# A change to a kernel

A Trainium2 kernel in raw Bass. Each change is traced through the code before it is run; then its result is given, and at the end why.

## The inputs

From the reference program:

~~~python
D_MODEL = 1024
BATCH = 1
SEQ = 512
DEPTH = 2
DEC_BATCH = 1
DEC_SEQ = 512
PAST_LEN = 128
N_MEM = 256
MEM_HEADS = 4
MEM_HEAD_DIM = 128
MEM_WIDTH = MEM_HEADS * MEM_HEAD_DIM
MLA_HEADS = 8
MLA_Q_RANK = 384
MLA_KV_RANK = 256
MLA_NOPE = 128
MLA_ROPE = 64
MLA_V = 128
MLA_QK = MLA_NOPE + MLA_ROPE
ROPE_THETA = 10000.0
SWA_HEADS = 16
SWA_KV_HEADS = 2
SWA_HEAD_DIM = 64
SWA_GROUP = SWA_HEADS // SWA_KV_HEADS
WINDOW = 128
BLOCK = 128
MIX_WIDTH = 1024
BRANCH_WIDTH = MIX_WIDTH + MEM_WIDTH
EPS = 1e-6
NEG = -1e30
N_A = (DEPTH + 1) // 2
N_B = DEPTH // 2
IN_A = MLA_Q_RANK + MLA_KV_RANK + MLA_ROPE + MEM_WIDTH + BRANCH_WIDTH
SPLIT_A = (MLA_Q_RANK, MLA_Q_RANK + MLA_KV_RANK, MLA_Q_RANK + MLA_KV_RANK + MLA_ROPE,
           MLA_Q_RANK + MLA_KV_RANK + MLA_ROPE + MEM_WIDTH)
SWA_Q_W = SWA_HEADS * SWA_HEAD_DIM
SWA_KV_W = SWA_KV_HEADS * SWA_HEAD_DIM
IN_B = SWA_Q_W + 2 * SWA_KV_W + MEM_WIDTH + BRANCH_WIDTH
kernel_name = 'hybrid_mla_swa_memory_encoder'
def setup_inputs(seed: int = 0) -> dict:
    key = jax.random.key(seed)
    ks = jax.random.split(key, 24)
    f32 = jnp.float32
    def nrm(k, shape, scale):
        return jax.random.normal(k, shape, f32) * scale
    def gain(k, shape):
        return 1.0 + 0.02 * jax.random.normal(k, shape, f32)
    return {
        'x_prompt': nrm(ks[0], (BATCH, SEQ, D_MODEL), 1.0),
        'x_sample': nrm(ks[1], (DEC_BATCH, DEC_SEQ, D_MODEL), 1.0),
        'mem_prompt': nrm(ks[2], (BATCH, N_MEM, D_MODEL), 1.0),
        'mem_sample': nrm(ks[3], (DEC_BATCH, N_MEM, D_MODEL), 1.0),
        'norm_in': gain(ks[4], (DEPTH, D_MODEL)),
        'w_out': nrm(ks[5], (DEPTH, BRANCH_WIDTH, D_MODEL), BRANCH_WIDTH ** -0.5),
        'mem_norm': gain(ks[6], (DEPTH, D_MODEL)),
        'w_mem_kv': nrm(ks[7], (DEPTH, D_MODEL, 2 * MEM_WIDTH), D_MODEL ** -0.5),
        'mem_q_norm': gain(ks[8], (DEPTH, MEM_HEAD_DIM)),
        'mem_k_norm': gain(ks[9], (DEPTH, MEM_HEAD_DIM)),
        'a_w_in': nrm(ks[10], (N_A, D_MODEL, IN_A), D_MODEL ** -0.5),
        'a_q_a_norm': gain(ks[11], (N_A, MLA_Q_RANK)),
        'a_w_q_b': nrm(ks[12], (N_A, MLA_Q_RANK, MLA_HEADS * MLA_QK), MLA_Q_RANK ** -0.5),
        'a_kv_a_norm': gain(ks[13], (N_A, MLA_KV_RANK)),
        'a_w_kv_b': nrm(ks[14], (N_A, MLA_KV_RANK, MLA_HEADS * (MLA_NOPE + MLA_V)), MLA_KV_RANK ** -0.5),
        'a_q_norm': gain(ks[15], (N_A, MLA_QK)),
        'a_k_norm': gain(ks[16], (N_A, MLA_QK)),
        'b_w_in': nrm(ks[17], (N_B, D_MODEL, IN_B), D_MODEL ** -0.5),
        'b_q_norm': gain(ks[18], (N_B, SWA_HEAD_DIM)),
        'b_k_norm': gain(ks[19], (N_B, SWA_HEAD_DIM)),
        'b_sink': nrm(ks[20], (N_B, SWA_HEADS), 0.5),
    }
def setup_inputs(seed=0):
    import zlib
    import numpy as np
    out = dict(_drawn_inputs(seed))
    spreads = {}
    factors = {'norm_in': 8.0,
     'mem_norm': 8.0,
     'mem_q_norm': 8.0,
     'mem_k_norm': 8.0,
     'a_q_a_norm': 8.0,
     'a_kv_a_norm': 8.0,
     'a_q_norm': 8.0,
     'a_k_norm': 8.0,
     'b_q_norm': 8.0,
     'b_k_norm': 8.0,
     'b_sink': 8.0}
    for name, (base, spread) in spreads.items():
        noise = np.random.default_rng([zlib.crc32(name.encode()), seed]).standard_normal(out[name].shape)
        drawn = base * np.exp(spread * noise) if base else spread * noise
        out[name] = __import__('jax').numpy.asarray(drawn.astype(out[name].dtype))
    for name, factor in factors.items():
        out[name] = (out[name] * factor).astype(out[name].dtype)
    return out
~~~

## The kernel

This version passes the check below. Parts that the changes do not touch are left out, as marked.

~~~python
import numpy as np
import concourse.bass as bass
from concourse import mybir
from concourse.alu_op_type import AluOpType as ALU
from contextlib import ExitStack
fp32 = mybir.dt.float32
fp32r = mybir.dt.float32r
ACT = mybir.ActivationFunctionType
AX = mybir.AxisListType.X
P = 128
GROUPS = 2
LAYERS = 2 * GROUPS
T = 512
NT = T // P
# ... lines 15 to 20 left out
QR, KVR, RO = 384, 256, 64
HA, NOPE, VD = 8, 128, 128
QK = NOPE + RO
# ... lines 24 to 27 left out
CH = 512
EPS = 1e-6
PAIRS = HA // 2
GAINS = ["in0", "in1", "mem0", "mem1", "mq0", "mq1", "mk0", "mk1", "qa", "kva", "qn", "kn", "bq", "bk"]
GAIN_W = [KD, KD, KD, KD, 1, 1, 1, 1, QR // P, KVR // P, 1, 1, 1, 1]
GAIN_AT = {n: sum(GAIN_W[:i]) for i, n in enumerate(GAINS)}
NGAIN = sum(GAIN_W)
# ... lines 35 to 50 left out
def plan():
    uses, tiles, chunks, steps = {}, [], {}, []
    order, held, nth = list(range(BANKS)), set(), [0] * BANKS
    def take(names, hold=False):
        for name in names:
            b = next(b for b in order if b not in held)
            order.remove(b)
            order.append(b)
            if hold:
                held.add(b)
            nth[b] += 1
            uses[name] = (b, nth[b])
# ... lines 63 to 65 left out
    def chunk(names, tensor, idx, ks, c0, width, lo="dve"):
# ... lines 67 to 95 left out
    for L in range(LAYERS):
        l = L % 2
        name = "ab"[l]
        if L == 0:
            take([("memT", L, j) for j in range(KD // 2)])
        chunk([("memV", L, j) for j in range(NM)], "mem", l, range(KD), MW, MW, MEM_LO)
        take([("xT", L, k) for k in range(KD)])
# ... lines 103 to 105 left out
        take([("memKT", L, j) for j in range(MH // 2)])
        stream = narrow(L, "gates")
        take([("mqT", L, 0), ("mqT", L, 1)])
        fill(stream, FILL["mem_q"])
        take([("mS", L, 0, j) for j in range(2)])
        fill(stream, FILL["mem_first"])
        for m in range(MH):
            if m + 1 < MH:
                take([("mS", L, m + 1, j) for j in range(2)])
            fill(stream, FILL["mem_s"])
            take([("mPT", L, m, kt) for kt in range(NM)])
            if m + 2 < MH:
                take([("mqT", L, m + 2)])
            fill(stream, FILL["mem_pt"])
            take([("mO", L, m)])
        held.clear()
        if l == 0:
            chunk(tokens("ckv", L), name, 0, range(KD), QR, KVR + RO)
# ... lines 124 to 126 left out
            take([("cT", L, j) for j in range(5)])
            fill(stream, FILL["a_first_q"])
            def a_proj(p, what):
                tensor, rows, width = ("qb", QR // P, 2 * QK) if what == "aQ" else ("kvb", KVR // P, CH)
                chunk(tokens(what, L, p), tensor, 0, range(rows), p * width, width)
            a_proj(0, "aQ")
# ... lines 133 to 139 stand in the diff
            for p in range(PAIRS):
                fill(stream, FILL["a_t"] if p > 0 else 0)
                take(tokens("aS", L, 2 * p))
                fill(stream, FILL["a_s0"])
# ... lines 144 to 146 left out
                take(tokens("aPT", L, 2 * p))
                fill(stream, FILL["a_pt0"])
                take(tokens("aS", L, 2 * p + 1))
                fill(stream, FILL["a_s1"])
                take([("aO", L, 2 * p)])
                if p + 1 < PAIRS:
                    a_proj(p + 1, "aKV")
                fill(stream, FILL["a_kv"])
# ... lines 155 to 161 stand in the diff
        else:
            chunk(tokens("bKV", L), name, 0, range(KD), 2 * CH, 2 * KVB * HD)
            chunk(tokens("bQ", L), name, 0, range(KD), 0, CH)
            stream = narrow(L, "late")
            fill(stream, FILL["b_q"])
            take([("bqT", L, 0), ("bkT", L, 0)])
            fill(stream, FILL["b_t"])
            take([("bS", L, 0, s) for s in range(len(SHARED))] + [("bqT", L, 1)])
            fill(stream, FILL["b_first"])
            take([("bS", L, 1, s) for s in range(len(SHARED))])
            fill(stream, FILL["b_second"])
            take([("bPT", L, 0, s) for s in range(len(SHARED))])
            for h in range(HB):
                if h == B_BARE + 1:
                    stream = narrow(L, "parts")
                if h + 2 < HB:
                    take([("bS", L, h + 2, s) for s in range(len(SHARED))])
                if h % 2 == 0 and h + 4 < HB:
                    take([("bqT", L, h // 2 + 2)])
                if h + 3 == HB // 2:
                    take([("bkT", L, 1)])
# ... lines 183 to 185 left out
                take([("bO", L, h)])
                fill(stream, WINDOW_FILL[h][1])
                if h + 1 < HB:
                    take([("bPT", L, h + 1, s) for s in range(len(SHARED))])
            held.clear()
        for c in range(2):
            chunk(tokens("out", L, c), "out", l, OUT_ROWS[l][c], c * CH, CH)
            if c == 0 and L + 1 < LAYERS:
                take([("memT", L + 1, j) for j in range(KD // 2)])
# ... lines 195 to 208 left out
def window(i):
    return max(0, i - 1), min(NT - 1, i + 1)
def span(i):
    return (window(i)[1] - window(i)[0] + 1) * P
PB = [[1280 * a + sum((window(j)[1] - window(j)[0] + 1) * P for j in range(i)) for i in range(NT)] for a in range(2)]
def trunk_kernel(nc, x, mem, w_a, w_b, w_out, w_mem, w_qb, w_kvb, gains, rope_gq, rope_gk, sink, cos, sin,
# ... lines 215 to 217 left out
    with ctx:
# ... lines 219 to 238 left out
        krT, _ = place("krT", [P, 2, 2, CH], fp32r)
        qT, o_qT = place("qT", [P, 3, 2, CH], fp32r)
# ... lines 241 to 245 left out
        q_st, o_q = place("q_st", [P, NT, 2 * QK], fp32)
        k_st, o_k = place("k_st", [P, NT, 2 * QK], fp32)
# ... lines 248 to 258 left out
        gcol, _ = place("gcol", [P, NGAIN], fp32)
# ... lines 260 to 284 left out
        with ExitStack() as turn, ExitStack() as block_end:
# ... lines 286 to 327 left out
            def bank(use):
                return psum[USES[use][0]]
# ... lines 330 to 335 left out
            def full(use):
                return bank_full[USES[use][0]], USES[use][1]
# ... lines 338 to 346 left out
            def vacant(use):
                return bank_read[USES[use][0]], USES[use][1] - 1
            def tile_free(n):
                return full(TILES[n][6]) if TILES[n][6] is not None else (w_used, sum(t[6] is None for t in TILES[:n + 1]))
# ... lines 351 to 356 stand in the diff
            @block.sync
            def _(sp):
                count = Counts()
                def load_mem(L):
                    if L % 2 == 1:
                        sp.wait_ge(*full(("aS", L - 1, HA - 1, NT - 1)))
                        for h in range(2):
                            sp.dma_start(bias[:, h, :], alibi[h]).then_inc(bias_in[h], 16)
                    elif L > 0:
                        sp.wait_ge(*full(("bS", L - 1, HB - 1, len(SHARED) - 1)))
# ... lines 367 to 371 left out
                def load_weights(lo, hi):
                    for n in range(lo, hi):
# ... lines 374 to 399 left out
            def _(act):
# ... lines 401 to 409 left out
                def hi(use, out, in_, gain=None, first=True):
                    if first:
                        act.wait_ge(*full(use))
                    act.activation(out, in_, ACT.Copy, scale=1.0 if gain is None else gain).then_inc(hi_done, 1)
                def square(use, in_, n):
                    act.wait_ge(*full(use))
# ... lines 416 to 421 left out
                def row_squares(rows, i):
                    if count("ssx") > 1:
                        act.wait_ge(ssx_ready, count.n["ssx"] - 1)
                    act.activation(sq_rows, rows[:, i, :], ACT.Square, accum_out=ss_x[:, i:i + 1]).then_inc(ssx_ready, 1)
# ... lines 426 to 429 left out
                def tanh(L, j):
                    act.wait_ge(*full(("gate", L, j)))
# ... lines 432 to 469 left out
                for L in range(LAYERS):
# ... lines 471 to 517 left out
                    for m in range(MH):
# ... lines 519 to 521 left out
                        for kt in range(NM):
                            hi(("mPT", L, m, kt), probT[:, 0, 2 * (m % 2) + kt, :], bank(("mPT", L, m, kt))[:])
# ... lines 524 to 528 left out
                    if l == 0:
                        w_hi_to(FIRST["cq", L, NT - 1] + SPLIT)
                        for i in range(NT):
                            square(("ckv", L, i), bank(("ckv", L, i))[:, 0:KVR + RO], KVR + RO)
# ... lines 533 to 536 left out
                        for j in range(5):
                            a = GAIN_AT["qa"] + j
                            hi(("cT", L, j), cT[:, j, 0, :], bank(("cT", L, j))[:], gcol[:, a:a + 1])
# ... lines 540 to 545 left out
                        def a_kv(p):
                            w_hi_to(CHUNKS["aKV", L, p, NT - 1][-1] + SPLIT)
                            for i in range(NT):
                                use = ("aKV", L, p, i)
                                kv = bank(use)[:].rearrange("p (h c) -> p h c", h=2)
                                square(use, kv[:, :, 0:NOPE], 2 * NOPE)
                                hi(use, vbuf[p % 2][:, 0, i, :].rearrange("p (h c) -> p h c", h=2), kv[:, :, NOPE:], first=False)
                            w_hi_to(CHUNKS["aKV", L, p, NT - 1][-1] + SPLIT + 1)
                        def a_t(p):
                            gq, gk = (gcol[:, GAIN_AT[n]:GAIN_AT[n] + 1] for n in ("qn", "kn"))
                            for j in range(2):
# ... lines 557 to 566 stand in the diff
                                act.wait_ge(max_ready, max_count(L, 2 * MH + NT * h + i + 1))
                                exp_tile(use, bank(use)[:], probS[:, i, :], h % 2, i)
                        def a_pt(h):
                            for k in range(NT):
                                hi(("aPT", L, h, k), probT[:, 0, k, :], bank(("aPT", L, h, k))[:])
# ... lines 572 to 605 left out
                    else:
                        w_hi_to(FIRST["bQ", L, NT - 1] + SPLIT)
                        for i in range(NT):
                            use = ("bKV", L, i)
                            square(use, bank(use)[:, 0:KVB * HD], KVB * HD)
                            hi(use, v0[:, 0, i, :].rearrange("p (c a d) -> p c a d", c=KVB, a=2),
                               bank(use)[:, KVB * HD:2 * KVB * HD].rearrange("p (c d) -> p c d", c=KVB).unsqueeze(2)
                               .to_broadcast([P, KVB, 2, HD]), first=False)
                        w_hi_to(FIRST["bQ2", L, 0, 1] + SPLIT)
# ... lines 615 to 626 stand in the diff
                                hi(("bPT", L, h, s), windowT[h % 2][:, 0, part], bank(("bPT", L, h, s))[:, 0:part.stop - part.start])
                        def b_exp(h):
                            act.wait_ge(max_ready, max_count(L, 2 * MH + h + 1))
                            if h + 2 < HB:
                                act.dma_start(bias[:, h % 2, :], alibi[h + 2]).then_inc(bias_in[h % 2], 16)
                            act.activation(esink[:, h % 2, :], nmax[:, h % 2, :], ACT.Exp, bias=sinks[:, h:h + 1]).then_inc(esink_ready, 1)
                            for s, blocks in enumerate(SHARED):
                                for i in blocks:
                                    n, c = span(i), SHARED_AT[i][1]
                                    exp_tile(("bS", L, h, s), bank(("bS", L, h, s))[:, c:c + n],
                                             prob[:, PB[h % 2][i]:PB[h % 2][i] + n], h % 2, i, last=i == blocks[-1])
# ... lines 638 to 674 left out
            def _(dve):
# ... lines 676 to 687 left out
                def lo(use, out, in_, hi_part, gain=None, last=True, ahead=0):
                    dve.wait_ge(hi_done, count("hi") + ahead)
                    hi_part = hi_part.bitcast(fp32)
                    if gain is None:
                        ins = dve.tensor_tensor(out, in_, hi_part, ALU.subtract)
                    else:
                        ins = dve.scalar_tensor_tensor(out=out, in0=in_, scalar=gain, in1=hi_part, op0=ALU.mult, op1=ALU.subtract)
                    if last:
                        ins.then_inc(read(use)[0], 1)
# ... lines 697 to 718 left out
                def row_norm(rows, i):
                    dve.wait_ge(rrx_ready, count("rrx"))
                    dve.tensor_scalar(xn[i], rows[:, i, :], rr_x[:, i:i + 1], None, ALU.mult).then_inc(xn_ready, 1)
# ... lines 722 to 726 left out
                def gated(use, j, rows=slice(0, P)):
                    dve.wait_ge(*full(use))
                    dve.scalar_tensor_tensor(out=gate[rows, j, :], in0=bank(use)[rows, :], scalar=0.5,
                                                          in1=gate[rows, j, :], op0=ALU.mult, op1=ALU.mult).then_inc(read(use)[0], 1)
# ... lines 731 to 744 left out
                def residual(L, q, b):
                    c, xs = PARTS[L % 2][q][0], xs_of[:, L // 2]
                    use = ("part", L, q, b)
                    dve.wait_ge(*full(use))
# ... lines 749 to 766 left out
                def normalise(uses, par, tiles):
                    link(over_sum(uses, par))
                    for i, t in enumerate(tiles):
                        dve.tensor_scalar(t, t, rinv[:, par, i:i + 1], None, ALU.mult).then_inc(p_ready, 1)
                def memory_rows(L):
# ... lines 772 to 777 left out
                    for j in range(KD // 2):
                        use = ("memT", L, j)
                        for s in range(2):
                            k = 2 * j + s
# ... lines 782 to 788 stand in the diff
                    dve.tensor_scalar(a, a, float(width) ** -0.5, None, ALU.mult).then_inc(gains_ready, 1)
                dve.wait_ge(gains_ready, 3)
                for L in range(LAYERS):
                    l, G = L % 2, L // 2
# ... lines 793 to 801 left out
                    for j in range(NM):
                        use = ("memV", L, j)
                        lo(use, v0[:, 1, 2 * j:2 * j + 2, :], bank(use)[:].rearrange("p (a b) -> p a b", a=2),
                           v0[:, 0, 2 * j:2 * j + 2, :])
                    for k in range(KD):
                        use = ("xT", L, k)
                        lo(use, actT[:, KD + k, :], bank(use)[:], actT[:, k, :],
                           gcol[:, GAIN_AT[f"in{l}"] + k:GAIN_AT[f"in{l}"] + k + 1])
# ... lines 810 to 822 left out
                    for j in range(MH // 2):
                        use = ("memKT", L, j)
                        lo(use, kT[:, 1, j, :], bank(use)[:], kT[:, 0, j, :], gcol[:, GAIN_AT[f"mk{l}"]:GAIN_AT[f"mk{l}"] + 1])
# ... lines 826 to 828 left out
                    def mem_max(m):
                        for j in range(2):
                            use = ("mS", L, m, j)
                            dve.wait_ge(*full(use))
# ... lines 833 to 856 left out
                    if l == 0:
# ... lines 858 to 864 left out
                        for i in range(NT):
                            dve.tensor_copy(kr_raw[:, i, :], bank(("ckv", L, i))[:, KVR:KVR + RO]).then_inc(kr_in, 1)
# ... lines 867 to 878 left out
                        def a_q(p):
# ... lines 880 to 885 left out
                            for i in range(NT):
                                use = ("aQ", L, p, i)
                                q = bank(use)[:, 0:2 * QK].rearrange("p (h d) -> p h d", h=2)
                                scale_heads(use, rope_in[:, i, :, :], q[:, :, NOPE:], rr[:, 2 * i:2 * i + 2], last=False)
                                scale_heads(use, q_st[:, i, 0:2 * NOPE].rearrange("p (h d) -> p h d", h=2), q[:, :, 0:NOPE],
                                            rr[:, 2 * i:2 * i + 2])
                        def a_kv(p):
                            w_lo_to(CHUNKS["aKV", L, p, NT - 1][-1] + SPLIT)
                            for i in range(NT):
                                use = ("aKV", L, p, i)
                                sums(2 * NOPE, 2, ss[:, 2 * i:2 * i + 2])
                                kv = bank(use)[:].rearrange("p (h c) -> p h c", h=2)
                                v = vbuf[p % 2]
                                lo(use, v[:, 1, i, :].rearrange("p (h c) -> p h c", h=2), kv[:, :, NOPE:],
                                   v[:, 0, i, :].rearrange("p (h c) -> p h c", h=2), last=False)
                            dve.wait_ge(sq_read, count.n["sq"])
                            sv = ss[:, 0:2 * NT].rearrange("p (t h) -> p t h", h=2)
                            dve.tensor_tensor(sv, sv, ss_kr[:].unsqueeze(2).to_broadcast([P, NT, 2]), ALU.add).then_inc(ss_ready, 1)
                            w_lo_to(CHUNKS["aKV", L, p, NT - 1][-1] + SPLIT + 1)
                            wait_rr()
                            for i in range(NT):
                                use = ("aKV", L, p, i)
                                kv = bank(use)[:].rearrange("p (h c) -> p h c", h=2)
                                scale_heads(use, k_st[:, i, 0:2 * NOPE].rearrange("p (h d) -> p h d", h=2), kv[:, :, 0:NOPE],
                                            rr[:, 2 * i:2 * i + 2])
                        def a_t(p):
                            gq, gk = (gcol[:, GAIN_AT[n]:GAIN_AT[n] + 1] for n in ("qn", "kn"))
                            for j in range(2):
# ... lines 914 to 923 stand in the diff
                                dve.wait_ge(*full(use))
                                dve.tensor_reduce(nmax[:, h % 2, i:i + 1], bank(use)[:], AX, ALU.max, negate=True).then_inc(max_ready, 1)
                        def a_p(h):
                            normalise([("aS", L, h, i) for i in range(NT)], h % 2, [probS[:, i, :] for i in range(NT)])
                        def a_pt(h):
                            for k in range(NT):
                                lo(("aPT", L, h, k), probT[:, 1, k, :], bank(("aPT", L, h, k))[:], probT[:, 0, k, :])
# ... lines 931 to 965 left out
                    else:
                        w_lo_to(FIRST["bQ", L, NT - 1] + SPLIT)
                        for i in range(NT):
                            sums(KVB * HD, KVB, ss[:, i * KVB:(i + 1) * KVB])
                            use = ("bKV", L, i)
                            lo(use, v0[:, 1, i, :].rearrange("p (c a d) -> p c a d", c=KVB, a=2),
                               bank(use)[:, KVB * HD:2 * KVB * HD].rearrange("p (c d) -> p c d", c=KVB).unsqueeze(2)
                               .to_broadcast([P, KVB, 2, HD]),
                               v0[:, 0, i, :].rearrange("p (c a d) -> p c a d", c=KVB, a=2), last=False)
                        w_lo_to(FIRST["bQ", L, NT - 1] + SPLIT + 1)
                        wait_rr()
                        for i in range(NT):
                            for a in range(2):
                                scale_heads(("bKV", L, i), ks_b[:, i, :, a, :],
                                            bank(("bKV", L, i))[:, 0:KVB * HD].rearrange("p (c d) -> p c d", c=KVB),
                                            rr[:, i * KVB:(i + 1) * KVB], last=a == 1)
                        after = FIRST["bQ2", L, 0, 1] + SPLIT
                        w_lo_to(after)
                        norm([("bQ", L, i) for i in range(NT)], CH, CH // HD,
# ... lines 985 to 997 stand in the diff
                                part = slice(SHARED_FROM[s], SHARED_FROM[s + 1])
                                lo(("bPT", L, h, s), windowT[h % 2][:, 1, part], bank(("bPT", L, h, s))[:, 0:part.stop - part.start],
                                   windowT[h % 2][:, 0, part])
                        def b_max(h):
                            dve.wait_ge(bias_in[h % 2], 16 * (HB // 2 * G + h // 2 + 1))
                            for s, blocks in enumerate(SHARED):
                                dve.wait_ge(*full(("bS", L, h, s)))
                                for i in blocks:
                                    scores = bank(("bS", L, h, s))[:, SHARED_AT[i][1]:SHARED_AT[i][1] + span(i)]
                                    c0 = (window(i)[0] - i + 1) * P
                                    ins = dve.tensor_tensor_reduce(out=scores, in0=scores, in1=bias[:, h % 2, c0:c0 + span(i)],
# ... lines 1009 to 1048 left out
                    for c in range(2):
# ... lines 1050 to 1053 left out
                        for i in range(NT):
                            use = ("out", L, c, i)
                            dve.wait_ge(*full(use))
# ... lines 1057 to 1061 left out
            def _(pool):
# ... lines 1063 to 1079 left out
                def rows(tiles):
# ... lines 1081 to 1091 left out
                def rotate(out, src, a, shape):
                    H = RO // 2
# ... lines 1094 to 1097 left out
                    first = (slice(None),) * (len(shape) - 1) + (slice(0, H),)
# ... lines 1099 to 1103 left out
                def probabilities(tiles, par):
                    pool.wait_ge(rinv_ready, count("rinv"))
                    for i, t in enumerate(tiles):
                        pool.tensor_tensor(t, t, rinv[:, par, i:i + 1].to_broadcast(list(t.shape)), ALU.mult).then_inc(p_pool, 1)
                pool.wait_ge(mhalf_set, 1)
                for L in range(LAYERS):
# ... lines 1110 to 1118 left out
                    if L == 0:
                        H = RO // 2
# ... lines 1121 to 1139 left out
                    if l == 0:
# ... lines 1141 to 1149 left out
                        def a_kv(p):
# ... lines 1151 to 1154 left out
                            nc.gpsimd.tensor_tensor(
                                dst, kr[:].unsqueeze(2).to_broadcast(shape),
                                rr[:, 0:2 * NT].rearrange("p (t h) -> p t h", h=2).unsqueeze(3).to_broadcast(shape), ALU.mult).then_inc(k_rope, 1)
# ... lines 1158 to 1169 left out
                    else:
                        def b_p(h):
                            tiles = []
                            for i in range(NT):
                                n = (window(i)[1] - window(i)[0] + 1) * P
                                tiles.append(prob[:, PB[h % 2][i]:PB[h % 2][i] + n])
                            probabilities(tiles, h % 2)
                        def late_scale(c, b):
# ... lines 1178 to 1184 left out
                            for s in range(2):
                                v = q[:, s, :].rearrange("p (h d) -> p h d", d=HD)
                                rs = r[:, s * NARROW // HD:(s + 1) * NARROW // HD]
                                pool.tensor_tensor(v, v, rs.unsqueeze(2).to_broadcast([P, NARROW // HD, HD]), ALU.mult).then_inc(late_q, 1)
# ... lines 1189 to 1202 left out
            def _(pe):
                count = Counts()
                def mm3(out, lhs, rhs, start, stop, skip=False):
# ... lines 1206 to 1211 stand in the diff
                        width = TILES[n][4]
                        pe.wait_ge(*tile_split(n))
                        w = (w_hi[:, n % SPLIT, 0:width], w_lo_t[:, n % SPLIT, 0:width])
                        for j, use in enumerate(uses):
                            if k == 0:
                                pe.wait_ge(*vacant(use))
                            lhs, rhs = operands(k, j, w)
                            ins = mm3(outs(use), lhs, rhs, k == 0, k == rows - 1)
                            if k == rows - 1:
                                ins.then_inc(full(use)[0], 1)
                        if k < rows - 1:
                            ins.then_inc(w_used, 1)
                def cols(w, j):
                    return tuple(x[:, j * P:(j + 1) * P] for x in w)
                def hT(k, i=None):
                    s = slice(0, T) if i is None else slice(i * P, (i + 1) * P)
# ... lines 1228 to 1233 left out
                def transposes(use, blocks, last=True, n=P):
                    for c, src in enumerate(blocks):
                        ins = nc.tensor.transpose(bank(use)[:, c * P:(c + 1) * P], src, ident[:])
                    if last:
                        ins.then_inc(full(use)[0], 1)
                def fill(n):
                    for _ in range(n):
# ... lines 1241 to 1245 left out
                        for b, use in enumerate(names):
                            if is_first:
                                pe.wait_ge(*vacant(use))
# ... lines 1249 to 1254 left out
                            else:
                                for s in range(2):
                                    rows = slice((2 * b + s) * P, (2 * b + s + 1) * P)
                                    ins = mm3(bank(use)[:, s * NARROW:(s + 1) * NARROW], (actT[:, k, rows], brlo[:, k, rows]),
                                              w, is_first and s == 0, is_last and s == 1, skip=True)
                            if is_last:
                                ins.then_inc(full(use)[0], 1)
                        if not is_last:
                            ins.then_inc(w_used, 1)
                def memory_rows(L):
                    for j in range(KD // 2):
                        pe.wait_ge(*vacant(("memT", L, j)))
                    for i in range(NM):
                        pe.wait_ge(xn_ready, count("xn"))
                        for k in range(KD):
# ... lines 1270 to 1272 left out
                            if i == NM - 1 and k % 2 == 1:
                                ins.then_inc(full(use)[0], 1)
                pe.wait_ge(first_in, 32)
                for L in range(LAYERS):
# ... lines 1277 to 1285 left out
                    for features in (range(KD - NM), range(KD - NM, KD)):
                        for i in range(NT):
                            if features[0] == 0:
                                pe.wait_ge(xn_ready, count("xn"))
                            for k in features:
                                use = ("xT", L, k)
                                if i == 0:
                                    pe.wait_ge(*vacant(use))
                                ins = nc.tensor.transpose(bank(use)[:, i * P:(i + 1) * P], xn[i][:, k * P:(k + 1) * P], ident[:])
                                if i == NT - 1:
                                    ins.then_inc(full(use)[0], 1)
# ... lines 1297 to 1303 left out
                    for j in range(MH // 2):
                        use = ("memKT", L, j)
                        pe.wait_ge(*vacant(use))
                        transposes(use, [k_mem_st[:, t, (2 * j + s) * MD:(2 * j + s + 1) * MD] for s in range(2) for t in range(NM)])
                    def mem_q(m):
                        pe.wait_ge(*vacant(("mqT", L, m)))
# ... lines 1310 to 1312 left out
                    def mem_s(m):
                        pe.wait_ge(*read(("mqT", L, m)))
                        pe.wait_ge(*read(("memKT", L, m // 2)))
                        for j in range(2):
                            use = ("mS", L, m, j)
                            pe.wait_ge(*vacant(use))
# ... lines 1319 to 1323 left out
                            ins.then_inc(full(use)[0], 1)
                    def mem_pv(m):
                        pe.wait_ge(p_pool, pool_count(L, NT * (m + 1)))
                        for kt in range(NM):
                            use = ("mPT", L, m, kt)
                            pe.wait_ge(*vacant(use))
# ... lines 1330 to 1335 left out
                        pe.wait_ge(*vacant(use))
                        for j in range(NM):
                            pe.wait_ge(*read(("memV", L, j)))
                        for kt in range(NM):
                            pe.wait_ge(*read(("mPT", L, m, kt)))
                            ins = mm3(bank(use)[:],
                                      tuple(v0[:, a, 2 * kt + m // 2, (m % 2) * MD:(m % 2 + 1) * MD] for a in range(2)),
                                      tuple(probT[:, a, 2 * (m % 2) + kt, :] for a in range(2)), kt == 0, kt == NM - 1)
                        ins.then_inc(full(use)[0], 1)
# ... lines 1345 to 1354 left out
                    if l == 0:
                        tok_chunk([("ckv", L, i) for i in range(NT)], KVR + RO)
# ... lines 1357 to 1361 left out
                        for j in range(5):
                            pe.wait_ge(*vacant(("cT", L, j)))
                            transposes(("cT", L, j), [c_st[:, i, j * P:(j + 1) * P] for i in range(NT)])
                        fill(FILL["a_first_q"])
                        def a_proj(p, what):
                            j0, rows, width = (0, QR // P, 2 * QK) if what == "aQ" else (QR // P, KVR // P, CH)
                            for j in range(rows):
                                pe.wait_ge(*read(("cT", L, j0 + j)))
                            project([(what, L, p, i) for i in range(NT)], rows,
                                    lambda k, i, w: (tuple(cT[:, j0 + k, a, i * P:(i + 1) * P] for a in range(2)), w),
                                    lambda use: bank(use)[:, 0:width])
                        def a_t(p):
                            for i in range(NT):
                                pe.wait_ge(*read(("aQ", L, p, i)))
# ... lines 1376 to 1395 stand in the diff
                                use = ("aPT", L, h, k)
                                pe.wait_ge(*vacant(use))
                                transposes(use, [probS[:, i, k * P:(k + 1) * P] for i in range(NT)])
                        def a_o(h):
                            use = ("aO", L, h)
                            pe.wait_ge(*vacant(use))
                            v = vbuf[(h // 2) % 2]
                            for k in range(NT):
                                pe.wait_ge(*read(("aPT", L, h, k)))
                                ins = mm3(bank(use)[:], tuple(v[:, a, k, (h % 2) * VD:(h % 2 + 1) * VD] for a in range(2)),
                                          tuple(probT[:, a, k, :] for a in range(2)), k == 0, k == NT - 1)
                            ins.then_inc(full(use)[0], 1)
# ... lines 1408 to 1436 left out
                    else:
                        tok_chunk([("bKV", L, i) for i in range(NT)], 2 * KVB * HD)
                        tok_chunk([("bQ", L, i) for i in range(NT)], CH)
                        def b_q(j):
# ... lines 1441 to 1445 left out
                            pe.wait_ge(*vacant(("bqT", L, j)))
                            transposes(("bqT", L, j), [qs_b[:, i, j * P:(j + 1) * P] for i in range(NT)])
                        def b_k(c):
                            for i in range(NT):
                                pe.wait_ge(*read(("bKV", L, i)))
                            pe.wait_ge(*vacant(("bkT", L, c)))
                            transposes(("bkT", L, c), [ks_b[:, i, c, :, :].rearrange("p a d -> p (a d)") for i in range(NT)])
                        def b_s(h):
                            pe.wait_ge(*read(("bqT", L, h // 2)))
                            pe.wait_ge(*read(("bkT", L, h // (HB // KVB))))
                            for s, blocks in enumerate(SHARED):
                                use = ("bS", L, h, s)
# ... lines 1458 to 1467 stand in the diff
                                use = ("bPT", L, h, s)
                                pe.wait_ge(*vacant(use))
                                parts = []
                                for k in blocks:
                                    for i in range(window(k)[0], window(k)[1] + 1):
                                        a = PB[h % 2][i] + (k - window(i)[0]) * P
# ... lines 1474 to 1476 left out
                        def b_o(h):
                            use = ("bO", L, h)
                            pe.wait_ge(*vacant(use))
                            c = h // (HB // KVB)
                            order = [k for blocks in SHARED for k in blocks]
                            for k in order:
                                lo_q, hi_q = window(k)
                                s, col = SHARED_AT[k]
                                pe.wait_ge(*read(("bPT", L, h, s)))
                                ins = mm3(bank(use)[:, lo_q * P:(hi_q + 1) * P],
                                          tuple(v0[:, a, k, c * P:(c + 1) * P] for a in range(2)),
                                          tuple(windowT[h % 2][:, a, SHARED_FROM[s] + col:SHARED_FROM[s] + col + span(k)]
                                                for a in range(2)), k == order[0], k == order[-1], skip=True)
                            ins.then_inc(full(use)[0], 1)
# ... lines 1491 to 1558 left out
~~~

## The check

Each version is built for the chip and then run in the instruction-level simulator with its race detector on. The run must end, and the outputs must be finite and agree with the reference within bounds. A version can fail by a data race, a semaphore race, a deadlock, NaN or inf, wrong values, a read of memory that it has not written, or a refusal by the build. The simulator fills memory that was never written with NaN and refuses most reads of bytes that still belong to an earlier tile.

## Change 1, to the kernel above

~~~diff
--- before.py
+++ after.py
@@ -133,7 +133,7 @@
             fill(stream, FILL["a_first_kv"])
             a_proj(0, "aKV")
             fill(stream, FILL["a_first_t"])
-            take([("aT", L, 0, j) for j in range(6)])
+            take([("aT", L, 0, j) for j in range(7)])
             fill(stream, FILL["a_gates"])
             held.clear()
             stream = narrow(L, "parts")
@@ -155,7 +155,7 @@
                 take(tokens("aPT", L, 2 * p + 1))
                 fill(stream, FILL["a_pt1"])
                 if p + 1 < PAIRS:
-                    take([("aT", L, p + 1, j) for j in range(6)])
+                    take([("aT", L, p + 1, j) for j in range(7)])
                 take([("aO", L, 2 * p + 1)])
             fill(stream, FILL["a_last"])
             held.clear()
@@ -351,6 +351,8 @@
             def tile_split(n):
                 eng = TILES[n][5]
                 return w_lo_dve if eng == "dve" else w_lo_pool, sum(t[5] == eng for t in TILES[:n + 1])
+            def half(a):
+                return slice(64 * a, 64 * a + 64)
             def late_heads(c, b):
                 return qs_b[:, 2 * b:2 * b + 2, CH + c * NARROW:CH + (c + 1) * NARROW]
             block = block_end.enter_context(nc.Block())
@@ -557,10 +559,10 @@
                                 hi(("aT", L, p, j), qT[:, j, 0, :], bank(("aT", L, p, j))[:], gq)
                             for j in range(2):
                                 hi(("aT", L, p, 2 + j), kT[:, 0, j, :], bank(("aT", L, p, 2 + j))[:], gk)
-                            hi(("aT", L, p, 4), qT[:, 2, 0, :], bank(("aT", L, p, 4))[:])
                             for j in range(2):
-                                hi(("aT", L, p, 5), krT[64 * j:64 * j + 64, 0, j, :],
-                                   bank(("aT", L, p, 5))[64 * j:64 * j + 64, :], first=j == 0)
+                                hi(("aT", L, p, 4), qT[half(j), 2, j, :], bank(("aT", L, p, 4))[half(j), :], first=j == 0)
+                            for j in range(2):
+                                hi(("aT", L, p, 5 + j), krT[:, 0, j, :], bank(("aT", L, p, 5 + j))[:])
                         def a_exp(h):
                             for i in range(NT):
                                 use = ("aS", L, h, i)
@@ -615,12 +617,11 @@
                         for i in range(NT):
                             square(("bQ", L, i), bank(("bQ", L, i))[:], CH)
                         def b_q(j):
-                            hi(("bqT", L, j), qT[:, j % 3, 0, :], bank(("bqT", L, j))[:], gcol[:, GAIN_AT["bq"]:GAIN_AT["bq"] + 1])
+                            for a in range(2):
+                                hi(("bqT", L, j), qT[half(a), j % 3, a, :], bank(("bqT", L, j))[half(a), :],
+                                   gcol[half(a), GAIN_AT["bq"]:GAIN_AT["bq"] + 1], first=a == 0)
                         def b_k(c):
-                            for a in range(2):
-                                rows = slice(64 * a, 64 * a + 64)
-                                hi(("bkT", L, c), krT[rows, 0, a, :], bank(("bkT", L, c))[rows, :],
-                                   gcol[rows, GAIN_AT["bk"]:GAIN_AT["bk"] + 1], first=a == 0)
+                            hi(("bkT", L, c), krT[:, 0, 0, :], bank(("bkT", L, c))[:], gcol[:, GAIN_AT["bk"]:GAIN_AT["bk"] + 1])
                         def b_pt(h):
                             for s in range(len(SHARED)):
                                 part = slice(SHARED_FROM[s], SHARED_FROM[s + 1])
@@ -782,7 +783,6 @@
                             lo(use, memT[:, 1, k, :], bank(use)[:, s * NMEM:(s + 1) * NMEM], memT[:, 0, k, :],
                                gcol[:, GAIN_AT[f"mem{L % 2}"] + k:GAIN_AT[f"mem{L % 2}"] + k + 1], last=s == 1, ahead=1 - s)
                 dve.memset(mhalf[:], -0.5).then_inc(mhalf_set, 1)
-                dve.memset(krT[:].bitcast(fp32), 0.0)
                 dve.wait_ge(first_in, 32)
                 for n, columns, width in (("mq0", 2, MD), ("qn", 1, QK), ("bq", 1, HD)):
                     a = gcol[:, GAIN_AT[n]:GAIN_AT[n] + columns]
@@ -914,10 +914,11 @@
                                 lo(("aT", L, p, j), qT[:, j, 1, :], bank(("aT", L, p, j))[:], qT[:, j, 0, :], gq)
                             for j in range(2):
                                 lo(("aT", L, p, 2 + j), kT[:, 1, j, :], bank(("aT", L, p, 2 + j))[:], kT[:, 0, j, :], gk)
-                            lo(("aT", L, p, 4), qT[:, 2, 1, :], bank(("aT", L, p, 4))[:], qT[:, 2, 0, :])
                             for j in range(2):
-                                rows = slice(64 * j, 64 * j + 64)
-                                lo(("aT", L, p, 5), krT[rows, 1, j, :], bank(("aT", L, p, 5))[rows, :], krT[rows, 0, j, :], last=j == 1)
+                                lo(("aT", L, p, 4), qT[half(1 - j), 2, j, :], bank(("aT", L, p, 4))[half(j), :],
+                                   qT[half(j), 2, j, :], last=j == 1)
+                            for j in range(2):
+                                lo(("aT", L, p, 5 + j), krT[:, 1, j, :], bank(("aT", L, p, 5 + j))[:], krT[:, 0, j, :])
                         def a_max(h):
                             for i in range(NT):
                                 use = ("aS", L, h, i)
@@ -985,13 +986,12 @@
                              lambda use: bank(use)[:].rearrange("p (h d) -> p h d", d=HD),
                              lambda i: qs_b[:, i, 0:CH].rearrange("p (h d) -> p h d", d=HD), after)
                         def b_q(j):
-                            lo(("bqT", L, j), qT[:, j % 3, 1, :], bank(("bqT", L, j))[:], qT[:, j % 3, 0, :],
-                               gcol[:, GAIN_AT["bq"]:GAIN_AT["bq"] + 1])
+                            for a in range(2):
+                                lo(("bqT", L, j), qT[half(1 - a), j % 3, a, :], bank(("bqT", L, j))[half(a), :],
+                                   qT[half(a), j % 3, a, :], gcol[half(a), GAIN_AT["bq"]:GAIN_AT["bq"] + 1], last=a == 1)
                         def b_k(c):
-                            for a in range(2):
-                                rows = slice(64 * a, 64 * a + 64)
-                                lo(("bkT", L, c), krT[rows, 1, a, :], bank(("bkT", L, c))[rows, :], krT[rows, 0, a, :],
-                                   gcol[rows, GAIN_AT["bk"]:GAIN_AT["bk"] + 1], last=a == 1)
+                            lo(("bkT", L, c), krT[:, 1, 0, :], bank(("bkT", L, c))[:], krT[:, 0, 0, :],
+                               gcol[:, GAIN_AT["bk"]:GAIN_AT["bk"] + 1])
                         dve.wait_ge(tables_in, 16 * 5)
                         def b_pt(h):
                             for s in range(len(SHARED)):
@@ -1206,6 +1206,9 @@
                     nc.tensor.matmul(out, lhs[0], rhs[0], start=start, stop=False, skip_group_check=skip)
                     nc.tensor.matmul(out, lhs[0], rhs[1], start=False, stop=False, skip_group_check=skip)
                     return nc.tensor.matmul(out, lhs[1], rhs[0], start=False, stop=stop, skip_group_check=skip)
+                def mm2(out, lhs, rhs, start):
+                    nc.tensor.matmul(out, lhs, rhs[0], start=start, stop=False)
+                    return nc.tensor.matmul(out, lhs, rhs[1], start=False, stop=True)
                 def project(uses, rows, operands, outs):
                     for k in range(rows):
                         n = CHUNKS[uses[-1]][k]
@@ -1376,20 +1379,25 @@
                                 pe.wait_ge(*read(("aKV", L, p, i)))
                             pe.wait_ge(q_rope, PAIRS * G + p + 1)
                             pe.wait_ge(k_rope, PAIRS * G + p + 1)
-                            for j, (st, c) in enumerate(((q_st, 0), (q_st, 1), (k_st, 0), (k_st, 1), (q_st, 2), (k_st, 2))):
+                            for j, (st, c) in enumerate(((q_st, 0), (q_st, 1), (k_st, 0), (k_st, 1), (q_st, 2))):
                                 pe.wait_ge(*vacant(("aT", L, p, j)))
                                 transposes(("aT", L, p, j), [st[:, i, c * P:(c + 1) * P] for i in range(NT)])
+                            for s in range(2):
+                                c = 2 * NOPE + s * RO
+                                pe.wait_ge(*vacant(("aT", L, p, 5 + s)))
+                                transposes(("aT", L, p, 5 + s), [k_st[:, i, c:c + RO].unsqueeze(1).to_broadcast([P, 2, RO])
+                                                                 for i in range(NT)])
                         def a_s(h):
                             p, s = h // 2, h % 2
-                            for j in (s, 2 + s, 4, 5):
+                            for j in (s, 2 + s, 4, 5 + s):
                                 pe.wait_ge(*read(("aT", L, p, j)))
                             for i in range(NT):
                                 use = ("aS", L, h, i)
                                 pe.wait_ge(*vacant(use))
                                 mm3(bank(use)[:], tuple(qT[:, s, a, i * P:(i + 1) * P] for a in range(2)),
                                     tuple(kT[:, a, s, :] for a in range(2)), True, False)
-                                mm3(bank(use)[:], tuple(qT[:, 2, a, i * P:(i + 1) * P] for a in range(2)),
-                                             tuple(krT[:, a, s, :] for a in range(2)), False, True).then_inc(full(use)[0], 1)
+                                mm2(bank(use)[:], qT[:, 2, s, i * P:(i + 1) * P],
+                                    tuple(krT[:, a, s, :] for a in range(2)), False).then_inc(full(use)[0], 1)
                         def a_pt(h):
                             pe.wait_ge(p_ready, NT * (HA * G + h + 1))
                             for k in range(NT):
@@ -1458,10 +1466,8 @@
                                 pe.wait_ge(*vacant(use))
                                 for i in blocks:
                                     c = SHARED_AT[i][1]
-                                    ins = mm3(bank(use)[:, c:c + span(i)],
-                                              tuple(qT[:, (h // 2) % 3, a, i * P:(i + 1) * P] for a in range(2)),
-                                              tuple(krT[:, a, h % 2, window(i)[0] * P:(window(i)[1] + 1) * P] for a in range(2)),
-                                              True, True)
+                                    ins = mm2(bank(use)[:, c:c + span(i)], qT[:, (h // 2) % 3, h % 2, i * P:(i + 1) * P],
+                                              tuple(krT[:, a, 0, window(i)[0] * P:(window(i)[1] + 1) * P] for a in range(2)), True)
                                 ins.then_inc(full(use)[0], 1)
                         def b_pt(h):
                             for s, blocks in enumerate(SHARED):
~~~

### Trace

1. The hunks in order.
 - Plan: two `take` calls go from 6 to 7 `aT` uses per pair.
 - New `half(a)` gives partitions 64a to 64a+64.
 - ACT `a_t`: `aT` 4 splits into two half copies to `qT[half(j), 2, j]`. `aT` 5 and 6 are copied whole to `krT[:, 0, j]`.
 - ACT `b_q` becomes two halves, and `b_k` becomes one whole copy to `krT[:, 0, 0]`.
 - The DVE memset of `krT` goes.
 - DVE `a_t`, `b_q`, `b_k`: matching `lo` calls, with `q` residues written to the opposite half.
 - PE: `mm2` is added. `a_t` transposes five banks and then two with `k_st` repeated through a broadcast. `a_s` waits on `5 + s` and uses `mm2`. `b_s` uses `mm2`.

2. Arithmetic of the stacked operand. For head s=0, `qT[half(0), 2, 0]` holds the high part of the q rope, and DVE writes the residue to `qT[half(1), 2, 0]` from `bank[half(0)] - qT[half(0), 2, 0]`. For s=1, rows 64-127 hold the high part and rows 0-63 the residue. The stationary column is therefore (qh, ql) or (ql, qh). Both halves of the moving operand must hold the same k. `mm2` with rhs[0] gives qh·kh + ql·kh, and with rhs[1] gives qh·kl + ql·kl. The old three terms are present, plus the small fourth. The value agrees if k is really duplicated.

3. Is k duplicated in type A? For s=0, c=256 and columns 256-319 are read twice. For s=1, c=320 and columns 320-383 are read twice. The old transpose with c=2 covered 256-383, head 0 then head 1, so these are the same columns. The source has 2×64=128 free elements and the output slice has 128 columns over 128 rows. Output rows 0-63 and 64-127 are equal. As a PE read, the broadcast is a step of 0 in a later dimension, with the partition still in dim 0, the form the Trainium skill requires of an operand in "SBUF — State Buffer". Whether the builder's transpose helper insists on a flat two-dimensional source is not printed; that remains a residual doubt, not a finding.

4. Is k duplicated in type B? `ks_b[:, i, c, :, :]` has its two copies written by `for a in range(2): scale_heads(..., ks_b[:, i, :, a, :]`, so bank `bkT` already carries both. The old code took rows 0-63 for a=0 and 64-127 for a=1; the new code takes all 128. The gain column was read at both row ranges before, so both hold `bk`. For h odd, `qT[:, (h // 2) % 3, 1, :]` has its high part in rows 64-127, where head h's query transposes. Right.

5. Does removal of the memset leave an unwritten byte? Before, zeros filled the half that no head wrote. Now type A writes `krT[:, 0, j]` on ACT and `krT[:, 1, j]` on DVE for j=0,1, all 128 partitions and 512 columns. Type B reads only index 0 of the third dimension, with both a written in full. `qT[:, 2, j]` has both halves written, as has `qT[:, j % 3, a]`. No printed reader meets an unwritten byte of either tensor. The memset had no increment, so no count moves.

6. The `hi` and `lo` counts. Type A per pair: 2+2+2+2 = 8 `hi` and 8 `lo` (before, 7 and 7). Type B: `b_q` is 2 and 2, `b_k` 1 and 1. `lo` waits on `count("hi") + ahead` with ahead 0, so call number k waits for increment k. Both engines list 0,1,2,3,4a,4b,5,6 in the same order. The bank is released once per use: for `aT` 4 only j=1 has `last`, while 5 and 6 use the default. Each use on ACT waits for full once; `first=False` follows a wait on the same use. Counts agree.

7. Can half copies collide? While ACT reads bank rows 64-127 for j=1, DVE may read rows 0-63 for j=0. "PSUM — Partial Sum Buffer" in the Trainium skill allows different quadrants of one bank at once. DVE's j=1 waits for ACT's second increment. In SBUF, DVE's j=0 writes half 1 of index 0 while ACT's j=1 writes half 1 of index 1: disjoint bytes. For `b_q` the same holds with a. No race.

8. Is the shifted output legal? DVE inputs start together (PSUM 64j, SBUF 64j, and in `b_q` the scalar `gcol[half(a)]` too), while the output starts at 64(1-j). There is one SBUF tensor input, so no case of two SBUF inputs in different quadrants. The held-instruction model in "VectorE: DVE Perf Modes" tracks input and output start quadrants separately, which supports different starts. Sixty-four partitions from 0 or 64 fit.

9. Overwrites of operands still in use. In type B, `bqT` j=2 is taken at h=0, slot 2; j=3 at h=2, slot 0, after `bS` head 4, while slot 0 served heads 0 and 1. PE matmuls complete in order, so full of `bqT` 3 follows those reads. `bkT` 1 is planned at h=5, after `bS` 7, the last head of c=0; head 8 waits `read(("bkT", L, 1))`. In type A the pair p+1 transposes follow `a_s(2p+1)` on PE by the plan's order, and ACT waits for their full.

10. `k_st` is now read last by `aT` 6. Could the next pair's writes overtake it? DVE's `k_st` writes for p+1 follow `aKV` p+1, which PE projects after `a_t(p)`. The pool rope write multiplies by `rr`, whose sums DVE makes from that same use. Transposes precede it in PE order. Closed for the printed writes.

11. Seven banks in rotation. How many are held at that point is left out. Suppose two are held, leaving six: `aT` 6 takes the bank of `aT` 0, and `vacant` waits for its release. PE has already issued `aT` 0, and ACT and DVE can read it without `aT` 6. `aO` then takes the next bank, that of `aT` 1, whose release likewise needs only issued work. A loop would need ACT or DVE to wait, before `aT` 0, for later PE work; the surrounding calls are left out and no printed line does so. Plan order and PE order match (0 to 6).

12. Accumulation flags. `a_s`: `mm3(..., True, False)` starts, then `mm2` with start False continues and its second matmul stops. `b_s`: each block starts and stops its own columns before the next block starts; clearing bits in the bank leaves finished data. `ins` is the last matmul, so the full increment covers all. The operands are still fp32r tensors.

13. Weighing. Values, counts, halves and initialisation all close. The riskiest new access is the duplicated 128-row read of `krT` without the memset, closed by `hi(("aT", L, p, 5 + j), krT[:, 0, j, :], ...)` and its `lo`. Left over are the unseen shape rule for the broadcast transpose and the unseen bank order. The forecast is a pass.

Verdict before the run: it passes the check (chance of passing: 80 in 100).

### Result

The version was refused by the build.

~~~text
AssertionError: matmul: the stationary operand (lhsT) lowers to [[1536, 128], [0, 2], [1, 64]], which must be a [K, M] pattern with exactly one free dimension (got 3 dims including the partition dim); slice or rearrange lhsT so its free dims merge (the compiler back end: "RHS AP can only have one free dimension")
  line 1202, in trunk_kernel: @block.tensor
  line 1420, in _: a_t(0)
  line 1388, in a_t: transposes(("aT", L, p, 5 + s), [k_st[:, i, c:c + RO].unsqueeze(1).to_broadcast([P, 2, RO])
  line 1239, in transposes: ins = nc.tensor.transpose(bank(use)[:, c * P:(c + 1) * P], src, ident[:])
~~~

## Trying a fix

The builder lowered the stationary operand to [[1536, 128], [0, 2], [1, 64]]. The 1536 is `NT * 2 * QK`, the `k_st` row; the step of 0 with count 2 is `.to_broadcast([P, 2, RO])`; 64 is `RO`. In `transposes`, `src` is the stationary operand, whose free part must be one dimension, and steps 0 and 1 cannot merge. The change set this off with its new `for s in range(2)` transposes; step 3 left the shape as a doubt. A repair can give rows 0-63 and 64-127 of `krT[:, a, s]` the same head's k. A flat `k_st` block 2 in `aT` 5 and 6 puts head j on `half(j)`, so the copies out can write both halves. This needs no left-out `k_st` writer or layout change. Type B's `ks_b` pair already merges through its rearrange.

~~~diff
--- before.py
+++ after.py
@@ -563,5 +563,6 @@
                                 hi(("aT", L, p, 4), qT[half(j), 2, j, :], bank(("aT", L, p, 4))[half(j), :], first=j == 0)
                             for j in range(2):
-                                hi(("aT", L, p, 5 + j), krT[:, 0, j, :], bank(("aT", L, p, 5 + j))[:])
+                                for a in range(2):
+                                    hi(("aT", L, p, 5 + j), krT[half(a), 0, j, :], bank(("aT", L, p, 5 + j))[half(j), :], first=a == 0)
                         def a_exp(h):
                             for i in range(NT):
@@ -919,5 +920,7 @@
                                    qT[half(j), 2, j, :], last=j == 1)
                             for j in range(2):
-                                lo(("aT", L, p, 5 + j), krT[:, 1, j, :], bank(("aT", L, p, 5 + j))[:], krT[:, 0, j, :])
+                                for a in range(2):
+                                    lo(("aT", L, p, 5 + j), krT[half(a), 1, j, :], bank(("aT", L, p, 5 + j))[half(j), :],
+                                       krT[half(j), 0, j, :], last=a == 1, ahead=1 - a)
                         def a_max(h):
                             for i in range(NT):
@@ -1380,12 +1383,7 @@
                             pe.wait_ge(q_rope, PAIRS * G + p + 1)
                             pe.wait_ge(k_rope, PAIRS * G + p + 1)
-                            for j, (st, c) in enumerate(((q_st, 0), (q_st, 1), (k_st, 0), (k_st, 1), (q_st, 2))):
+                            for j, (st, c) in enumerate(((q_st, 0), (q_st, 1), (k_st, 0), (k_st, 1), (q_st, 2), (k_st, 2), (k_st, 2))):
                                 pe.wait_ge(*vacant(("aT", L, p, j)))
                                 transposes(("aT", L, p, j), [st[:, i, c * P:(c + 1) * P] for i in range(NT)])
-                            for s in range(2):
-                                c = 2 * NOPE + s * RO
-                                pe.wait_ge(*vacant(("aT", L, p, 5 + s)))
-                                transposes(("aT", L, p, 5 + s), [k_st[:, i, c:c + RO].unsqueeze(1).to_broadcast([P, 2, RO])
-                                                                 for i in range(NT)])
                         def a_s(h):
                             p, s = h // 2, h % 2
~~~

Every type A transpose now reads a flat 128-column block, so the refusal goes. ACT and DVE each make 10 numbered calls per pair, and `ahead=1 - a` holds both residue copies until both high copies are done, which also keeps the two engines off one bank quadrant. The bank is released once. New risk is the partition shift on ACT and DVE; older risk is the seventh bank in a plan partly unseen. Both look smaller than the gain. Chance of passing: 79 in 100.

The patched version passed the check.

The pass confirms the flat source and the copies into both halves under the check; the patched version was not run on a chip. The patch cures the fault. It gives up the duplicating transpose and one whole copy per bank: `aT` 5 and 6 now receive the same block, each copied by two calls per engine, and DVE's first residue waits for both high copies. No run tested that extra wait alone.

## Why change 1 failed

The data of a transpose is the stationary operand, as in the Trainium skill's `out = in.T @ identity` beside `lhsT.T @ rhs`, and the message allows that operand one free dimension. Two free dimensions merge only where the outer step equals the inner run, here 64. Before the change, `(k_st, 2)` gave a plain 128-column slice, and the memset of `krT` supplied zeros in the half that no head wrote, so no k had to be repeated.

On a chip. The build refuses this version, so no program exists and nothing reaches a chip.

The trace in hindsight. Step 3 has the columns and the partition rule right, but it stopped short of the deciding point. It called the step-0 source "the form the Trainium skill requires of an operand" and kept the flat-source question as "a residual doubt, not a finding". The page it names settles that partitions come from dim 0 and that later dims are element steps; that does not make every such pattern a legal stationary operand.

The doubt was the right one, but step 13 gave it little weight. Step 13 went wrong in naming the read of `krT`, a plain slice, as the riskiest new access and in forecasting a pass: the access that failed is the broadcast source of the transpose. The printed code pointed to it: `bkT` is transposed from `ks_b[:, i, c, :, :].rearrange("p a d -> p (a d)")`, which merges two stored copies into one free dimension, and the other printed `aT`, `aPT`, `xT` and `bqT` sources are single slices.

Step 11 rests on a supposed number of held banks; the patched version keeps the seventh use and ended its run. The counts in step 6, 7 before and 8 after, are right for the failing version, as is the four-term product in step 2.

To carry over. When a change feeds a broadcast or multi-dimensional view to a TensorE transpose, or to a matmul without `perf_mode=DoubleRow` as `lhsT`, write out its [step, count] pairs: that view is the stationary operand, and its free dimensions must merge into one, which a step of 0 before a unit-step run prevents.
